# Causal masking in the forget-attention row-maximum pass: mask matmul on the tensor engine replaced by an in-place update of the key-bias row on the vector engine, with query tiles taken in descending order

A Trainium2 kernel in raw Bass, reviewed for correctness before it was run.

## The reference

~~~python
import jax, jax.numpy as jnp
from jax import lax
import numpy as np
D_MODEL = 1024
BATCH = 1
SEQ = 1024
DEPTH = 1
CHUNK = 64
N_META = 16
BLOCK = 128
HEAD_DIM = 64
SWA_WINDOW = 128
SWA_WIN_CHUNKS = SWA_WINDOW // CHUNK
SWA_Q_HEADS = 8
SWA_KV_HEADS = 2
SWA_GROUP = SWA_Q_HEADS // SWA_KV_HEADS
SWA_WIDTH = SWA_Q_HEADS * HEAD_DIM
SWA_KV_WIDTH = SWA_KV_HEADS * HEAD_DIM
FOX_HEADS = 8
FOX_WIDTH = FOX_HEADS * HEAD_DIM
RMS_EPS = 1e-6
ATTN_SCALE = HEAD_DIM ** -0.5
NEG_INF = -1e30
IN_SPLITS = (SWA_WIDTH, SWA_KV_WIDTH, SWA_KV_WIDTH, SWA_WIDTH,
             FOX_WIDTH, FOX_WIDTH, FOX_WIDTH, FOX_WIDTH, FOX_HEADS,
             D_MODEL, D_MODEL)
D_IN = sum(IN_SPLITS)
kernel_name = "hybrid_swa_sink_fox_gated_block"
def _rmsnorm(x, g):
    x32 = x.astype(jnp.float32)
    y = x32 * lax.rsqrt(jnp.mean(x32 * x32, axis=-1, keepdims=True) + RMS_EPS)
    return (y * g.astype(jnp.float32)).astype(x.dtype)
def _alibi_slopes(n):
    return jnp.exp2(-8.0 * jnp.arange(1, n + 1, dtype=jnp.float32) / n)
def _attend_with_sinks(q, k, v, bias, sinks):
    logits = jnp.einsum('bntkgd,bnckd->bnkgtc', q, k).astype(jnp.float32) * ATTN_SCALE + bias
    sink = jnp.broadcast_to(sinks.astype(jnp.float32)[:, :, None, None], logits.shape[:-1] + (1,))
    probs = jax.nn.softmax(jnp.concatenate([logits, sink], axis=-1), axis=-1)[..., :-1]
    return jnp.einsum('bnkgtc,bnckd->bntkgd', probs.astype(v.dtype), v)
def _swa_branch(q, k, v, sinks):
    b, l = q.shape[0], q.shape[1]
    s = l - N_META
    nb = s // BLOCK
    slopes = _alibi_slopes(SWA_Q_HEADS).reshape(SWA_KV_HEADS, SWA_GROUP)
    q = q.reshape(b, l, SWA_KV_HEADS, SWA_GROUP, HEAD_DIM)
    pm = jnp.arange(N_META, dtype=jnp.float32)
    dist_mm = jnp.abs(pm[:, None] - pm[None, :])
    out_m = _attend_with_sinks(q[:, None, :N_META], k[:, None, :N_META], v[:, None, :N_META],
                               -slopes[:, :, None, None] * dist_mm, sinks)
    out_m = out_m.reshape(b, N_META, SWA_WIDTH)
    qr = q[:, N_META:].reshape(b, nb, BLOCK, SWA_KV_HEADS, SWA_GROUP, HEAD_DIM)
    def band(t):
        tr = t[:, N_META:]
        prev = jnp.pad(tr, ((0, 0), (BLOCK, 0), (0, 0), (0, 0)))[:, :s]
        bnd = jnp.concatenate([prev.reshape(b, nb, BLOCK, SWA_KV_HEADS, HEAD_DIM),
                               tr.reshape(b, nb, BLOCK, SWA_KV_HEADS, HEAD_DIM)], axis=2)
        meta = jnp.broadcast_to(t[:, None, :N_META], (b, nb, N_META, SWA_KV_HEADS, HEAD_DIM))
        return jnp.concatenate([meta, bnd], axis=2)
    kr, vr = band(k), band(v)
    a = jnp.arange(BLOCK)[:, None]
    c = jnp.arange(2 * BLOCK)[None, :]
    n = jnp.arange(nb)[:, None, None]
    ci = a // CHUNK
    cj = c // CHUNK - BLOCK // CHUNK
    band_ok = (cj <= ci) & (ci - cj < SWA_WIN_CHUNKS) & (n * BLOCK - BLOCK + c >= 0)
    band_dist = jnp.abs(a - c + BLOCK).astype(jnp.float32)
    meta_dist = (N_META + n * BLOCK + a - jnp.arange(N_META)[None, None, :]).astype(jnp.float32)
    dist = jnp.concatenate([meta_dist, jnp.broadcast_to(band_dist, (nb, BLOCK, 2 * BLOCK))], axis=-1)
    ok = jnp.concatenate([jnp.ones((nb, BLOCK, N_META), dtype=bool), band_ok], axis=-1)
    bias = jnp.where(ok[:, None, None], -slopes[None, :, :, None, None] * dist[:, None, None], NEG_INF)
    out_r = _attend_with_sinks(qr, kr, vr, bias, sinks).reshape(b, s, SWA_WIDTH)
    return jnp.concatenate([out_m, out_r], axis=1)
def _fox_branch(q, k, v, log_f):
    b, l = q.shape[0], q.shape[1]
    nblk = -(-l // BLOCK)
    lp = nblk * BLOCK
    c_key = jnp.cumsum(log_f, axis=1).transpose(0, 2, 1)
    qb = jnp.pad(q, ((0, 0), (0, lp - l), (0, 0), (0, 0))).reshape(
        b, nblk, BLOCK, FOX_HEADS, HEAD_DIM).transpose(1, 0, 2, 3, 4)
    cb = jnp.pad(c_key, ((0, 0), (0, 0), (0, lp - l))).reshape(
        b, FOX_HEADS, nblk, BLOCK).transpose(2, 0, 1, 3)
    pos = jnp.arange(lp).reshape(nblk, BLOCK)
    key_pos = jnp.arange(l)
    def block(args):
        qi, ci, pi = args
        logits = jnp.einsum('bthd,bshd->bhts', qi, k).astype(jnp.float32) * ATTN_SCALE
        logits = logits + (ci[..., :, None] - c_key[:, :, None, :])
        logits = jnp.where(pi[:, None] >= key_pos[None, :], logits, NEG_INF)
        probs = jax.nn.softmax(logits, axis=-1)
        return jnp.einsum('bhts,bshd->bthd', probs.astype(v.dtype), v)
    out = lax.map(block, (qb, cb, pos))
    return out.transpose(1, 0, 2, 3, 4).reshape(b, lp, FOX_WIDTH)[:, :l]
def setup_inputs(seed: int = 0) -> dict:
    key = jax.random.key(seed)
    ks = jax.random.split(key, 12)
    f32 = jnp.float32
    x = jax.random.normal(ks[0], (BATCH, SEQ, D_MODEL), f32)
    meta_tokens = jax.random.normal(ks[1], (N_META, D_MODEL), f32)
    g_pre = 1.0 + 0.1 * jax.random.normal(ks[2], (DEPTH, D_MODEL), f32)
    w_in = jax.random.normal(ks[3], (DEPTH, D_MODEL, D_IN), f32) * D_MODEL ** -0.5
    b_forget = 3.0 + 0.5 * jax.random.normal(ks[4], (DEPTH, FOX_HEADS), f32)
    b_gate = 0.1 * jax.random.normal(ks[5], (DEPTH, 2, D_MODEL), f32)
    sinks = 0.5 * jax.random.normal(ks[6], (DEPTH, SWA_KV_HEADS, SWA_GROUP), f32)
    w_up_swa = jax.random.normal(ks[7], (DEPTH, SWA_WIDTH, D_MODEL), f32) * SWA_WIDTH ** -0.5
    w_up_fox = jax.random.normal(ks[8], (DEPTH, FOX_WIDTH, D_MODEL), f32) * FOX_WIDTH ** -0.5
    w_out = jax.random.normal(ks[9], (DEPTH, D_MODEL, D_MODEL), f32) * D_MODEL ** -0.5
    g_post = 1.0 + 0.1 * jax.random.normal(ks[10], (DEPTH, D_MODEL), f32)
    return {"x": x, "meta_tokens": meta_tokens, "g_pre": g_pre, "w_in": w_in,
            "b_forget": b_forget, "b_gate": b_gate, "sinks": sinks,
            "w_up_swa": w_up_swa, "w_up_fox": w_up_fox, "w_out": w_out, "g_post": g_post}
def reference(x, meta_tokens, g_pre, w_in, b_forget, b_gate, sinks, w_up_swa, w_up_fox, w_out, g_post):
    b = x.shape[0]
    h = jnp.concatenate([jnp.broadcast_to(meta_tokens[None].astype(x.dtype), (b, N_META, D_MODEL)), x], axis=1)
    l = h.shape[1]
    split_idx = np.cumsum(IN_SPLITS)[:-1].tolist()
    for i in range(DEPTH):
        u = _rmsnorm(h, g_pre[i])
        qa, ka, va, za, qf, kf, vf, zf, ff, ga, gf = jnp.split(u @ w_in[i], split_idx, axis=-1)
        y_swa = _swa_branch(qa.reshape(b, l, SWA_Q_HEADS, HEAD_DIM),
                            ka.reshape(b, l, SWA_KV_HEADS, HEAD_DIM),
                            va.reshape(b, l, SWA_KV_HEADS, HEAD_DIM), sinks[i]) * jax.nn.silu(za)
        log_f = jax.nn.log_sigmoid((ff + b_forget[i]).astype(jnp.float32))
        y_fox = _fox_branch(qf.reshape(b, l, FOX_HEADS, HEAD_DIM),
                            kf.reshape(b, l, FOX_HEADS, HEAD_DIM),
                            vf.reshape(b, l, FOX_HEADS, HEAD_DIM), log_f) * jax.nn.silu(zf)
        merged = (jax.nn.sigmoid(ga + b_gate[i, 0]) * (y_swa @ w_up_swa[i])
                  + jax.nn.sigmoid(gf + b_gate[i, 1]) * (y_fox @ w_up_fox[i]))
        h = h + _rmsnorm(merged @ w_out[i], g_post[i])
    return h[:, N_META:]
_drawn_inputs = setup_inputs
def setup_inputs(seed=0):
    import zlib
    import numpy as np
    out = dict(_drawn_inputs(seed))
    spreads = {}
    factors = {}
    for name, (base, spread) in spreads.items():
        noise = np.random.default_rng([zlib.crc32(name.encode()), seed]).standard_normal(out[name].shape)
        drawn = base * np.exp(spread * noise) if base else spread * noise
        out[name] = __import__('jax').numpy.asarray(drawn.astype(out[name].dtype))
    for name, factor in factors.items():
        out[name] = (out[name] * factor).astype(out[name].dtype)
    return out
~~~

## The kernel before

This version passed the check below.

Parts that the change does not touch are left out, as marked.

~~~python
from contextlib import ExitStack
import numpy as np
import concourse.bass as bass
from concourse import mybir
F32 = mybir.dt.float32
F32R = mybir.dt.float32r
BF16 = mybir.dt.bfloat16
ALU = mybir.AluOpType
ACT = mybir.ActivationFunctionType
P = 128
D_MODEL = 1024
SEQ = 1024
N_META = 16
LENGTH = SEQ + N_META
HEAD = 64
HEADS = 8
CHUNK = 64
KT = D_MODEL // P
HK = KT // 2
NQ = SEQ // P
NK = NQ + 1
BANK = 512
EPS = 1e-6
SCALE = HEAD ** -0.5
MASK = -1e30
BIG = 3e38
PAIRS = 4
W_SWA = N_META + CHUNK + P
F_LOW = 32
A_ROWS = N_META + CHUNK
HALF = N_META + BANK
COL_QA, COL_KA, COL_VA, COL_ZA = 0, 512, 640, 768
COL_QF, COL_KF, COL_VF, COL_ZF = 1280, 1792, 2304, 2816
COL_FF, COL_GA, COL_GF = 3328, 3336, 4360
TOKENS = [(0, N_META + 2 * P)] + [(N_META + 2 * P * x, 2 * P) for x in range(1, 4)]
PLAIN = [("f", 0), ("ks", 0), ("kf", 0), ("vs", 0), ("vf", 0), ("kf", 1), ("vf", 1), ("kf", 2), ("vf", 2), ("vf", 3),
         ("kf", 3)]
COUPLES = ([(("qf", x), ("qf", x + 1)) for x in (0, 2)] + [(("qs", x), ("qs", x + 1)) for x in (0, 2)]
           + [(("zs", x), ("zs", x + 1)) for x in (0, 2)] + [(("zf", x), ("zf", x + 1)) for x in (0, 2)]
           + [((b, x), (b, x + 1)) for b in ("ga", "gf") for x in (0, 2, 4, 6)])
N_COUPLES = len(COUPLES)
U_RING = 4
V_RING = 4
EARLY_CHUNKS = 12
POOL_GAINS = (3, 4, 6, 7, 8)
SLOTS_A = 4
OPS = 7
PRODUCT_BANKS = 6
SLOTS_B = 6
MAX_BANK, MAX_RING = 6, 2
MAX_START, MAX_PER_HEAD = 13, 11
S_BANKS, MS_BANKS, Y_BANKS, Y_SWA_BANK = (6, 7, 4), (0, 5), (1, 2), 3
S_RING = len(S_BANKS)
PT_RING = 6
PSWA_RING = 2
PROB_RING = 3
UP_BANK = {(0, 0, 0): 6, (0, 0, 1): 7, (1, 0, 0): 4, (1, 0, 1): 3, (0, 1, 0): 1, (0, 1, 1): 0, (1, 1, 0): 5,
           (1, 1, 1): 2}
UP_SLOTS = 3
AGAIN_RING = 3
def steepness(hh):
    return 2.0 ** -hh
def plain_steps():
# ... lines 64 to 96 left out
    for m in range(NQ + 4):
# ... lines 98 to 111 left out
        if tile:
            steps.append(dict(kind="u_norm", n=m))
        steps += [drain(x) for x in last]
        last = now
        steps += [dict(kind="split_w", entry=e) for e, turn in enumerate((1, 3, 4, 9)) if turn == m]
    steps += [drain(x) for x in last]
    sums = [("val", 0, 0), ("val", 0, 1), ("val", 0, 2), ("hi", 0), ("val", 2, 0), ("val", 2, 1), ("val", 2, 2),
            ("hi", 2), ("val", 1, 0), ("val", 1, 1), ("hi", 1), ("val", 3, 0), ("val", 3, 1), ("hi", 3), ("lo", 0),
            ("lo", 2), ("lo", 1), ("lo", 3)]
    turn = 0
    for e in range(3, len(PLAIN)):
        for c in range(4):
            ch = chunk(e, c)
# ... lines 125 to 127 left out
            steps.append(drain(ch))
            if c == 1 and e + 1 < len(PLAIN):
                steps.append(dict(kind="split_w", entry=e + 1))
            if e == 3 and c < 2:
                steps.append(dict(kind="forget", t=c))
            if e == 4 and c == 2:
                count["dve"] += 1
                steps.append(dict(kind="columns", g=count["group"], who="dve", n=count["dve"]))
                count["group"] += 1
            if e >= 5:
                for _ in range(2 if sums and sums[0][0] == "hi" else 1):
                    if sums:
                        x = sums.pop(0)
                        steps.append(dict(kind="t_" + x[0], t=x[1], x=x[2] if x[0] == "val" else 0, n=turn))
                        turn += 1
            if (e, c) in ((8, 2), (9, 3)):
                steps.append(dict(kind="load_couple", p=e - 8))
            if e == 9 and c == 1:
                steps.append(dict(kind="sums", p=0))
            if e == 9 and c in (2, 3):
                steps.append(dict(kind="prep", i=c - 2))
            if e == 10 and c in (1, 2):
                steps.append(dict(kind="prep", i=c + 1))
    assert not sums
    return steps, count
def products():
    out = []
    for p in range(N_COUPLES + 1):
        if p < N_COUPLES:
            out.append((p, "A11"))
        if p:
            out += [(p - 1, "S4"), (p - 1, "A22")]
        if p < N_COUPLES:
            out += [(p, "S2"), (p, "S1"), (p, "A12"), (p, "S3")]
    return out
def maxima_steps():
    out, n = {}, 0
    for head in range(HEADS):
        start = MAX_START + MAX_PER_HEAD * head
        todo = [(t, x, c0, w, x == len(pieces_of(t)) - 1) for t in range(NQ) for x, (c0, w) in enumerate(pieces_of(t))]
        for y, (t, x, c0, w, last) in enumerate(todo):
            out.setdefault(start + y // 2, []).append(dict(head=head, t=t, x=x, c0=c0, w=w, last=last, n=n,
                                                           final=y == len(todo) - 1))
            n += 1
    return out, n
def pieces_of(t):
    n = t + 1
    k = -(-(N_META + P * n) // BANK)
    per = sorted(n // k + (1 if x < n % k else 0) for x in range(k))
    out, at = [], 0
    for x, c in enumerate(per):
        w = P * c + (N_META if x == 0 else 0)
        out.append((at, w))
        at += w
    return out
def key_tile(q, i):
    r0 = max(BANK * q, P * i - N_META if i else 0)
    w = BANK * (q + 1) - r0
    keys = min(P, LENGTH - P * i)
    shift = r0 - (P * i - N_META)
    masked = min(P - shift, w) if shift < P else 0
    return r0, w, keys, masked, shift
def attention_steps():
    steps = []
    def score(i):
        return item("score", i)
    def trans(i):
        return item("trans", i)
    def item(kind, i):
        return dict(kind=kind, i=i, j=i // NQ, t=i % NQ)
    ITEMS = PAIRS * NQ
    units = [(j, q, i) for j in range(PAIRS) for q in range(2) for i in range(4 * q + 5)]
    per = len(units) // PAIRS
    spread = len(units) - 8
    next_item, unnormed, normed, untransposed, unvalued = 0, None, None, None, None
    closing = []
    for u, (j, q, i) in enumerate(units):
        first, last = i == 0, i == 4 * q + 4
        x = u % per
        steps.append(dict(kind="tile", j=j, q=q, i=i, u=u, first=first, last=last))
        if j + 1 < PAIRS:
            for turn, what in ((1, "load_queries"), (2, "load_z"), (3, "load_keys"), (5, "load_values")):
# ... lines 210 to 213 left out
        untransposed, normed = normed, unnormed
        if unnormed is not None:
            steps.append(item("norm", unnormed))
            unnormed = None
# ... lines 218 to 220 left out
        if u:
            pj, pq, pi = units[u - 1]
            steps.append(dict(kind="values", j=pj, q=pq, i=pi, u=u - 1, first=pi == 0, last=pi == 4 * pq + 4))
        if slot:
            steps.append(item("exp", next_item))
            unnormed = next_item
            next_item += 1
        if closing and closing[0][0] <= u:
            steps += closing.pop(0)[1]
        if unvalued is not None:
            steps.append(item("pv_swa", unvalued))
            unvalued = None
# ... lines 233 to 282 left out
def build(nc, x, meta_tokens, g_pre, w_in, b_forget, b_gate, sinks, w_up_swa, w_up_fox, w_out, g_post,
# ... lines 284 to 296 left out
    neg_c_dram = nc.dram_tensor("neg_c_dram", (HEADS, LENGTH), F32).ap()
    kd = nc.dram_tensor("k_dram", (PAIRS + 1, 2, P, LENGTH), F32).ap()
    qd = nc.dram_tensor("q_dram", (2 * PAIRS, 2, P, SEQ), F32).ap()
    vd = nc.dram_tensor("v_dram", (PAIRS + 1, LENGTH, P), F32).ap()
    zd = nc.dram_tensor("z_dram", (2 * PAIRS, P, SEQ), F32).ap()
    gd = nc.dram_tensor("g_dram", (2, KT, P, SEQ), F32).ap()
    max_dram = nc.dram_tensor("max_dram", (HEADS, NQ, P), F32).ap()
    windows = nc.dram_tensor("k_windows", (2, P, NQ, W_SWA), F32).ap()
    with ExitStack() as ctx:
        def sb(name, shape, dt=F32, on=ctx):
            return on.enter_context(nc.sbuf_tensor(name, shape, dt))
        def sem(name):
            return ctx.enter_context(nc.semaphore(name))
        PS = ctx.enter_context(nc.psum_tensor("PS", [P, 8, BANK], F32))
# ... lines 311 to 375 left out
        QA, QB, KA, KB, VF = [None] * 2, [None] * 2, [None] * 2, [None] * 2, [None] * 2
# ... lines 377 to 584 left out
        KS_USES = 16
# ... lines 586 to 591 left out
        def u_group(low, n, half):
# ... lines 593 to 598 left out
            return (uB2_lo if low else uB2_hi)[:, :, c0:c0 + P]
        def bank4(bank, r):
            return PS[:, bank, :].rearrange("p (k t) -> p k t", k=4)[:, :, 0:r]
        def bank_of(k):
# ... lines 603 to 607 left out
        VALS, TS = 10, 4
# ... lines 609 to 618 left out
        RESULT = {"A12": (0, 0), "S3": (1, 1), "S4": (0, 1), "A22": (1, 0)}
# ... lines 620 to 650 left out
        N_USES = n_use
# ... lines 652 to 657 left out
        Q_USES = 4 * 4 * 2
        Z_USES = Q_USES + 4 * 4
# ... lines 660 to 665 left out
        PER = len(units) // PAIRS
# ... lines 667 to 674 left out
        Y_SPLITS = sum(1 for st in steps_c if st["kind"] == "split_y")
        FOX_LOADS, FIRST_LOADS = 12, 12
        MAX_LOADS = 4
        ITEMS = PAIRS * NQ
        CONST_LOADS = 4
        ALL_CLEARED = 17
        T_ORDER = (0, 2, 1, 3)
# ... lines 682 to 739 left out
        def load_queries_fox(queue, j, done, t0, t1):
# ... lines 741 to 747 left out
            for h, row in enumerate((HEAD, 0)):
                queue.dma_start(QB[n][row:row + 1, h, cols].bitcast(F32),
                                max_dram[2 * j + h, t0:t1].rearrange("(o t) q -> o (t q)", o=1)).then_inc(done, 16)
        def load_keys_fox(queue, j, done, c0, c1):
            n, cols = j % 2, slice(c0, c1)
            k_hi, k_lo = (kd[1 + j, x][:, cols] for x in range(2))
# ... lines 754 to 765 left out
        def _(sp):
# ... lines 767 to 789 left out
            def load_queries(j, half):
# ... lines 791 to 794 left out
                sp.dma_start(QBs[Q0, :, cols].bitcast(F32), q_lo).then_inc(q_swa_loaded[half], 16)
            def load_maxima(head):
                if head:
                    sp.wait_ge(max_scored, n_maxima // HEADS * head)
                    sp.wait_ge(max_reduced, n_maxima // HEADS * head)
                else:
                    stage_b_stored(sp, 8)
# ... lines 802 to 805 left out
                for part in (Q0, Q1):
                    sp.dma_start(max_q[part].bitcast(F32), qd[PAIRS + j, 0][half]).then_inc(max_loaded, 16)
                for x, part in enumerate((Q0, Q1)):
                    sp.dma_start(max_k[part].bitcast(F32), kd[1 + j, x][half]).then_inc(max_loaded, 16)
                sp.dma_start(max_c[:, :], neg_c_dram[head:head + 1, :].to_broadcast([P, LENGTH])
                             ).then_inc(max_c_loaded, 16)
# ... lines 812 to 826 left out
            with nc.allow_non_contiguous_dma(reason="small constants"):
# ... lines 828 to 879 left out
                for i, (p, name) in enumerate(prods):
# ... lines 881 to 917 left out
                    if i == MAX_START + MAX_PER_HEAD * (HEADS - 1) + 7:
                        sp.wait_ge(max_reduced, n_maxima)
                        sp.wait_ge(max_scored, n_maxima)
                        sp.wait_ge(windows_stored, 16 * 8)
                        for x, rows_ in enumerate((Q0, Q1)):
                            sp.dma_start(kk_s[rows_].bitcast(F32), windows[x].rearrange(
                                "(g r) t w -> r g t w", g=2)).then_inc(swa_loaded, 16)
                    elif (p, name) == (N_COUPLES - 2, "S4"):
                        stage_b_stored(sp, Q_USES)
                        sp.wait_ge(op_ready, len(prods))
                        for half in range(2):
                            load_queries(0, half)
# ... lines 930 to 950 left out
                stage_b_stored(sp, N_USES)
                sp.wait_ge(product_done, len(prods))
                sp.wait_ge(consumed, consumed_n)
                load_z(0)
                sp.wait_ge(folded, n_fold)
                for st in steps_c:
# ... lines 957 to 977 left out
                    elif kind == "score" and st["t"] % 4 == 3 and st["j"] + 1 < PAIRS:
                        sp.wait_ge(ms_filled, st["ms"] + 1)
                        load_queries(st["j"] + 1, st["t"] // 4)
                sp.wait_ge(tile_done, 2 * len(units))
                sp.wait_ge(ms_filled, den_ms[2 * PAIRS - 2] + 1)
                load_tanh(0)
# ... lines 984 to 1005 left out
        def _(pool):
            def prep_low(i):
                p, name = prods[i]
                pool.wait_ge(op_hi_ready, i + 1)
                nc.gpsimd.tensor_tensor(ops[:, i % OPS, 1], op_source(p, name), ops[:, i % OPS, 0].bitcast(F32),
                                        ALU.subtract).then_inc(op_ready, 1)
            def split_up(d):
                s = d % UP_SLOTS
                pool.wait_ge(up_hi_ready, d + 1)
                nc.gpsimd.tensor_tensor(up_lo[s][:, :, :], up_raw[s][:, :, :], up_hi[s][:, :, :].bitcast(F32),
                                        ALU.subtract).then_inc(up_ready, 1)
            for st in steps_a:
                kind = st["kind"]
                if kind == "split_w":
# ... lines 1020 to 1022 left out
                    if PLAIN[e][0] == "f":
                        cols = slice(0, HEADS)
                        nc.gpsimd.tensor_tensor(w_forget[:, :, F_LOW:F_LOW + HEADS], raw[:, s, :, cols],
                                                w_forget[:, :, cols].bitcast(F32),
                                                ALU.subtract).then_inc(w_ready, 1)
                    else:
                        nc.gpsimd.tensor_tensor(w_plain[:, t, 1], raw[:, s], w_plain[:, t, 0].bitcast(F32),
                                                ALU.subtract).then_inc(w_ready, 1)
                elif kind == "u_square" and st["n"] in POOL_GAINS:
                    n = st["n"]
# ... lines 1033 to 1297 left out
        def _(dve):
            chain = [0]
            def link(ins):
                chain[0] += 1
                ins.then_inc(dve_chain, 1)
# ... lines 1303 to 1308 left out
            def weight_sums(p, part):
# ... lines 1310 to 1318 left out
                elif part == 1:
                    dve.wait_ge(sums_ready, 4 * p + 1)
                    nc.vector.tensor_tensor(s2, s1, a11, ALU.subtract).then_inc(sums_ready, 1)
                elif part == 2:
                    nc.vector.tensor_tensor(s3, a11, a21, ALU.subtract).then_inc(sums_ready, 1)
                else:
                    dve.wait_ge(sums_ready, 4 * p + 2)
                    nc.vector.tensor_tensor(s4, a12, s2, ALU.subtract).then_inc(sums_ready, 1)
            nc.vector.memset(stat[:, :, :], 1.0).then_inc(cleared, 1)
            nc.vector.memset(f_ones[:, :], 1.0).then_inc(cleared, 1)
# ... lines 1329 to 1333 left out
            for st in steps_a:
# ... lines 1335 to 1357 left out
                elif kind == "u_lo":
# ... lines 1359 to 1362 left out
                    nc.vector.tensor_tensor(u_group(True, n, half), bank4(g % U_RING, r),
                                            u_group(False, n, half).bitcast(F32),
                                            ALU.subtract).then_inc(u_ready, 1)
                elif kind == "drain":
                    ch = st["ch"]
# ... lines 1368 to 1375 left out
                    elif "use" in st:
# ... lines 1377 to 1380 left out
                        nc.vector.tensor_tensor(stage_a[:, n % SLOTS_A, 0:ch["w"]], src, hi.bitcast(F32),
                                                ALU.subtract).then_inc(low_ready, 1)
                    else:
                        done = sum(1 for g in group_owner if g < values_before[ch["entry"]])
# ... lines 1385 to 1387 left out
                elif kind == "values":
                    for g in st["groups"]:
                        if g["who"] == "dve":
                            n, w = g["use"], P * len(g["tiles"])
                            r = N_META if len(g["tiles"]) == 1 else P
                            stage_a_free(dve, n)
                            dve.wait_ge(transposed, g["g"] + 1)
# ... lines 1395 to 1400 left out
                elif kind == "forget" and st["t"] == 0:
# ... lines 1402 to 1410 left out
                    nc.vector.scalar_tensor_tensor(out=f_e[:, :], in0=f_x[:, :], scalar=-1.0, in1=f_x[:, :],
                                                   op0=ALU.mult, op1=ALU.max).then_inc(f_step, 1)
                    link(nc.vector.tensor_scalar(f_x[:, :], f_x[:, :], -1.0, 0.0, ALU.mult, ALU.max))
                elif kind == "forget":
                    dve.wait_ge(f_back, 2)
                    link(nc.vector.tensor_tensor(f_x[:, :], f_x[:, :], f_e[:, :], ALU.add))
                    nc.vector.tensor_tensor_scan(neg_c_rows[:, :], f_ones[:, :], f_x[:, :], 0.0, ALU.mult,
                                                 ALU.add).then_inc(neg_c_ready, 1)
                elif kind == "t_val":
                    t, x = st["t"], st["x"]
                    v = t_val[t][:, :, :]
                    if (t, x) == (0, 0):
                        dve.wait_ge(u_ready, 2 * NK)
                        dve.wait_ge(neg_c_stored, 16)
                        dve.wait_ge(group_freed["dve"], columns_freed)
                    if t == 1:
                        dve.wait_ge(t_val_ready, 2)
                    if t == 3:
                        dve.wait_ge(t_val_ready, 3)
                    first, op, second, last = {
                        (0, 0): (B12[0], ALU.subtract, B11[0], False), (0, 1): (v, ALU.add, B12[1], False),
                        (0, 2): (v, ALU.subtract, B11[1], True),
                        (2, 0): (B22[0], ALU.subtract, B12[0], False), (2, 1): (v, ALU.add, B22[1], False),
                        (2, 2): (v, ALU.subtract, B12[1], True),
                        (1, 0): (t_val[2][:, :, :], ALU.add, B11[0], False), (1, 1): (v, ALU.add, B11[1], True),
                        (3, 0): (B21[0], ALU.subtract, t_val[1][:, :, :], False), (3, 1): (v, ALU.add, B21[1], True)}[t, x]
                    a, b = (z.bitcast(F32) if z.dtype == F32R else z for z in (first, second))
                    ins = nc.vector.tensor_tensor(v, a, b, op)
                    if last:
                        ins.then_inc(t_val_ready, 1)
                    else:
                        link(ins)
                elif kind == "t_lo":
                    t = st["t"]
                    dve.wait_ge(t_hi_ready, TS)
                    nc.vector.tensor_tensor(t_lo[t][:, :, :], t_val[t][:, :, :], t_hi[t][:, :, :].bitcast(F32),
                                            ALU.subtract).then_inc(t_ready, 1)
                elif kind == "sums":
                    for part in range(4):
                        weight_sums(st["p"], part)
            def reduce_maxima(i):
                for st in maxima.get(i, []):
                    head, t, x, w, n = st["head"], st["t"], st["x"], st["w"], st["n"]
                    j, g = head // 2, head % 2
                    if t == 0:
                        dve.wait_ge(max_c_loaded, 16 * (head + 1))
                        if j >= 2:
                            dve.wait_ge(max_rounded, j - 1)
                    dve.wait_ge(max_scored, n + 1)
                    if x:
                        dve.wait_ge(max_reduced, n)
                    elif n >= 2:
                        dve.wait_ge(max_reduced, n - 1)
                    dst = neg_max_fox[:, j % 2, g, t:t + 1] if st["last"] else piece_max[:, n % 3:n % 3 + 1]
                    nc.vector.tensor_tensor_reduce(junk[:, n % 2, 0:w], PS[:, MAX_BANK + n % MAX_RING, 0:w],
                                                   max_c[:, st["c0"]:st["c0"] + w], -1.0,
                                                   piece_max[:, (n - 1) % 3:(n - 1) % 3 + 1] if x else BIG,
                                                   ALU.add, ALU.min, dst).then_inc(max_reduced, 1)
                    if st["final"] and g:
                        dve.wait_ge(max_reduced, n + 1)
                        if j >= 2:
                            dve.wait_ge(max_turned, j - 1)
                        nc.vector.tensor_copy(neg_max_r[:, j % 2, :],
                                              neg_max_fox[:, j % 2].rearrange("p g t -> p (g t)")
                                              ).then_inc(max_rounded, 1)
            for part in range(4):
                weight_sums(1, part)
            for i, (p, name) in enumerate(prods):
                if p == N_COUPLES - 1 and name in ("A12", "S3"):
                    dve.wait_ge(product_done, i)
                    for h, part in ((0, Q1), (1, Q0)):
                        if name == "A12":
                            nc.vector.memset(QB[0][part, h, :].bitcast(F32), 0.0).then_inc(halves_ready[0], 1)
                        else:
                            nc.vector.memset(KB[0][part, h, :].bitcast(F32), 1.0).then_inc(halves_cleared, 1)
                elif (p, name) == (N_COUPLES - 1, "S1"):
                    dve.wait_ge(op_ready, len(prods))
                    nc.vector.memset(QBs[Q1].bitcast(F32), 0.0).then_inc(halves_cleared, 1)
                elif (p, name) == (N_COUPLES - 1, "S4"):
                    dve.wait_ge(product_done, i)
                    for h, part in ((0, Q1), (1, Q0)):
                        nc.vector.memset(QB[1][part, h, :].bitcast(F32), 0.0).then_inc(halves_ready[1], 1)
                if name == "S2":
                    if p == 0:
                        stage_a_stored(dve, count_a["stage"])
                    if p:
                        dve.wait_ge(folded, fold_n[p - 1, "S4"])
                    dve.wait_ge(e1_ready, p + 1)
# ... lines 1499 to 1529 left out
                if kind[0] == "q":
# ... lines 1531 to 1533 left out
                    nc.vector.scalar_tensor_tensor(out=stage_b[:, (n + 1) % SLOTS_B, :], in0=src,
                                                   scalar=q_column(kind, r["j"]), in1=hi.bitcast(F32), op0=ALU.mult,
                                                   op1=ALU.subtract).then_inc(finished, 1)
                elif kind[0] == "z":
                    dst = stage_b[:, n % SLOTS_B, :].bitcast(F32)
# ... lines 1539 to 1541 left out
            for st in steps_c:
                kind = st["kind"]
                if kind == "load_z" and st["j"] == 1:
                    dve.wait_ge(product_done, len(prods))
                    for h, part in ((0, Q1), (1, Q0)):
                        nc.vector.memset(KB[1][part, h, :].bitcast(F32), 1.0).then_inc(halves_cleared, 1)
# ... lines 1548 to 1621 left out
                elif kind == "split_y":
                    s, cols = st["s"], slice(BANK * st["c0"], BANK * st["c1"])
                    dve.wait_ge(y_hi_ready, st["n"] + 1)
                    nc.vector.tensor_tensor(y_lo[:, s, cols], y[:, s, cols], y_hi[:, s, cols].bitcast(F32),
                                            ALU.subtract).then_inc(y_split, 1)
            for st in steps_d:
                kind = st["kind"]
# ... lines 1629 to 1636 left out
                elif kind == "merge":
# ... lines 1638 to 1640 left out
                    nc.vector.scalar_tensor_tensor(out=m_lo[:, d, tok], in0=tanh_g[:, (2 * d + c) % 4, 0, :],
                                                   scalar=0.5, in1=m_hi[:, d, tok].bitcast(F32), op0=ALU.mult,
                                                   op1=ALU.subtract).then_inc(m_ready, 1)
                elif kind == "split_out":
                    k = st["k"]
                    dve.wait_ge(wo_hi_ready, k + 1)
                    lo, rw, hi = ((wo_lo[:, k, :], wo_raw[:, k, :], wo_hi[:, k, :]) if k < HK else
                                  (wo_lo_late[:, k - HK, :], wo_raw_late[:, k - HK, :], wo_hi_late[:, k - HK, :]))
                    nc.vector.tensor_tensor(lo, rw, hi.bitcast(F32), ALU.subtract).then_inc(wo_ready, 1)
                elif kind == "out":
                    n = st["n"]
# ... lines 1652 to 1687 left out
        def _(pe):
            def three(dst, hi_w, lo_w, hi, lo, first, last):
                pe.matmul(dst, hi_w, hi, start=first, stop=False)
                pe.matmul(dst, hi_w, lo, start=False, stop=False)
# ... lines 1692 to 1698 left out
            for st in steps_a:
# ... lines 1700 to 1712 left out
                elif kind == "project":
# ... lines 1714 to 1721 left out
                    for k in range(KT):
                        hi, lo = u_part(False, k, t0, w), u_part(True, k, t0, w)
                        if st["name"][0] == "f":
                            if k:
                                pe.matmul(dst[0:HEADS], w_forget[:, k - 1, 0:HEADS], u_part(True, k - 1, t0, w),
                                          start=False, stop=False)
                            if k == KT - 1:
                                pe.matmul(dst[0:HEADS], w_forget[:, k, 0:HEADS], lo, start=False, stop=False)
                            ins = pe.matmul(dst[0:F_LOW + HEADS], w_forget[:, k, :], hi,
                                            start=k == 0, stop=k == KT - 1)
# ... lines 1732 to 1735 left out
                elif kind == "values":
                    pe.wait_ge(*drained[last_chunk[st["entry"]]])
                    for g in st["groups"]:
                        free_bank_of(g["g"])
                        for x, i in enumerate(g["tiles"]):
                            r = min(P, LENGTH - P * i)
                            ins = pe.transpose(PS[0:r, g["g"] % V_RING, x * P:(x + 1) * P], v_t[:, P * i:P * i + r],
# ... lines 1743 to 1746 left out
                    free_bank_of(st["g"])
                    for i in range(NK):
                        r = min(P, LENGTH - P * i)
                        ins = pe.transpose(PS[0:r, st["g"] % V_RING, i * HEADS:(i + 1) * HEADS],
                                           neg_c_rows[:, P * i:P * i + r], ident[0:HEADS, 0:HEADS])
                    ins.then_inc(transposed, 1)
            def denominators(st):
                f, k = 2 * st["j"] + st["q"], st["ms"]
                for h in range(2):
                    pe.wait_ge(*acc_free[2 * unit_of[st["j"], st["q"], 4 * st["q"] + 4] + h])
                ms_wait(pe, k)
                for h in range(2):
                    ins = pe.matmul(PS[h * HEAD:(h + 1) * HEAD, MS_BANKS[k % 2], :], ones[:, :],
                                    acc[:, f % 2, h, :], start=True, stop=True)
                ins.then_inc(ms_filled, 1)
            for i, (p, name) in enumerate(prods):
                pe.wait_ge(op_ready, i + 1)
                if i == 0:
                    for who in ("act", "dve"):
                        pe.wait_ge(group_freed[who], count_a[who])
                elif i == 1:
                    pe.wait_ge(t_ready, TS)
                elif i == 4:
                    pe.wait_ge(chunk_drained, count_a["plain"])
                    pe.wait_ge(low_ready, count_a["high"])
                elif i >= PRODUCT_BANKS:
                    pe.wait_ge(*product_freed(*prods[i - PRODUCT_BANKS]))
                hi, lo = u_operand(name)
                for k in range(HK):
                    ins = three(product(p, name), ops[:, i % OPS, 0, k, :], ops[:, i % OPS, 1, k, :], hi[:, k, :],
                                lo[:, k, :], k == 0, k == HK - 1)
                ins.then_inc(product_done, 1)
                if i in turns:
                    j = turns[i]
                    pe.wait_ge(max_rounded, j + 1)
                    pe.transpose(PS[0:2 * NQ, MAX_BANK, 0:P], neg_max_r[:, j % 2, :].bitcast(F32),
                                 ident[:, :]).then_inc(max_turned, 1)
                for st in maxima.get(i, []):
                    head, t, n, w, c0 = st["head"], st["t"], st["n"], st["w"], st["c0"]
                    if t == 0:
                        pe.wait_ge(max_loaded, 16 * MAX_LOADS * (head + 1))
                        if head and head % 2 == 0:
                            pe.wait_ge(max_copied, head // 2)
                    if n >= MAX_RING:
                        pe.wait_ge(max_reduced, n - MAX_RING + 1)
                    bank = PS[:, MAX_BANK + n % MAX_RING, :]
                    ins = pe.matmul(bank[:, 0:w], max_q[:, t * P:(t + 1) * P], max_k[:, c0:c0 + w], start=True,
                                    stop=not st["last"])
                    if st["last"]:
                        ins = pe.matmul(bank[:, w - P:w], ident_b, causal, start=False, stop=True)
                    ins.then_inc(max_scored, 1)
            for st in steps_c:
                kind = st["kind"]
                if kind == "score":
                    i, j, t, k = st["i"], st["j"], st["t"], st["ms"]
                    tok = slice(t * P, (t + 1) * P)
                    if i == 0:
                        pe.wait_ge(swa_loaded, 16 * 2)
                        pe.wait_ge(halves_cleared, 1)
                        pe.wait_ge(folded, n_fold)
                    pe.wait_ge(q_swa_loaded[t // 4], 48 * (j + 1))
                    ms_wait(pe, k)
                    bank = PS[:, MS_BANKS[k % 2], :]
                    for g in range(2):
                        dst = bank[:, g * W_SWA:(g + 1) * W_SWA]
                        pe.matmul(dst, QAs[:, g, tok], kk_s[:, g, t, :], start=True, stop=False)
                        ins = pe.matmul(dst, QBs[:, g, tok], kk_s[:, g, t, :], start=False, stop=True)
                    ins.then_inc(ms_filled, 1)
                elif kind == "tile":
                    j, q, i, u = st["j"], st["q"], st["i"], st["u"]
                    n = j % 2
                    r0, w, keys, masked, shift = key_tile(q, i)
                    tok, kk = slice(r0, r0 + w), slice(P * i, P * i + keys)
                    if u == 0:
                        pe.wait_ge(max_reduced, n_maxima)
                        pe.wait_ge(max_copied, PAIRS)
                        pe.wait_ge(folded, fold_n[N_COUPLES - 1, "U2"])
                    if (j, q, i) == (0, 0, 0):
                        pe.wait_ge(fox_first, 16 * FIRST_LOADS)
                        pe.wait_ge(halves_cleared, 3)
                    elif i == 0 and q == (0 if j else 1):
                        pe.wait_ge(fox_loaded[j], 16 * (FOX_LOADS if j else 10))
                        pe.wait_ge(halves_cleared, 3 + 2 * n)
                    for h in range(2):
                        x = 2 * u + h
                        dst = PS[0:keys, S_BANKS[x % S_RING], 0:w]
                        if x >= S_RING:
                            pe.wait_ge(fox_exp, x - S_RING + 1)
                        pe.matmul(dst, KA[n][:, h, kk], QA[n][:, h, tok], start=True, stop=False)
                        ins = pe.matmul(dst, KB[n][:, h, kk], QB[n][:, h, tok], start=False, stop=not masked)
                        if not masked:
                            ins.then_inc(tile_done, 1)
                    if masked:
                        for h in range(2):
                            pe.matmul(PS[0:keys, S_BANKS[(2 * u + h) % S_RING], 0:masked], causal[:, 0:keys],
                                      ident_b[:, shift:shift + masked], start=False, stop=True).then_inc(tile_done, 1)
                elif kind == "values":
                    j, q, i, u = st["j"], st["q"], st["i"], st["u"]
                    f = 2 * j + q
                    r0, w, keys, masked, shift = key_tile(q, i)
                    c0 = r0 - BANK * q
                    if u == 0:
                        pe.wait_ge(folded, n_fold)
                    if st["first"] and f >= 2:
                        pe.wait_ge(fox_y, f - 1)
                    for h in range(2):
                        x = 2 * u + h
                        pe.wait_ge(fox_exp, x + 1)
                        ins = pe.matmul(PS[h * HEAD:(h + 1) * HEAD, Y_BANKS[f % 2], c0:c0 + w],
                                        VF[j % 2][0:keys, i, h * HEAD:(h + 1) * HEAD],
                                        p_fox[0:keys, x % PT_RING, 0:w], start=st["first"], stop=st["last"])
                    ins.then_inc(fox_valued, 1)
                elif kind == "den":
# ... lines 1860 to 1889 left out
            for st in steps_d:
                kind = st["kind"]
                if kind == "up":
# ... lines 1893 to 1898 left out
                    if d < 2:
                        pe.wait_ge(fox_exp, 2 * len(units))
                        pe.wait_ge(swa_y, ITEMS)
                        pe.wait_ge(y_split, (5, Y_SPLITS - 1 + c)[b])
# ... lines 1903 to 1935 left out
_INS = ["x", "meta_tokens", "g_pre", "w_in", "b_forget", "b_gate", "sinks", "w_up_swa", "w_up_fox", "w_out",
# ... lines 1937 to 1955 left out
def kernel(**inputs):
# ... lines 1957 to 1962 left out
    for name, a in data.items():
        arrays[f"in_{name}_dram"] = a
        args.append(nc.dram_tensor(f"in_{name}_dram", a.shape, mybir.dt.from_np(a.dtype), kind="ExternalInput").ap())
    args.append(nc.dram_tensor("out_dram", (1, SEQ, D_MODEL), F32, kind="ExternalOutput").ap())
# ... lines 1967 to 1969 left out
~~~

## The change

The row-maximum pass used an extra accumulating matmul of `ident_b` and `causal` for every query tile, to mask the diagonal block of the scores. The change removes those 64 matmuls from the tensor engine and folds the mask into the broadcast bias `max_c`, which the vector reduction already adds. Query tiles now run from last to first, so a diagonal block that has been masked lies beyond every column that later tiles of the same head read. A `first` flag replaces `t == 0` for the once-per-head waits.

~~~diff
--- before.py
+++ after.py
@@ -163,11 +163,12 @@
 def maxima_steps():
     out, n = {}, 0
     for head in range(HEADS):
         start = MAX_START + MAX_PER_HEAD * head
-        todo = [(t, x, c0, w, x == len(pieces_of(t)) - 1) for t in range(NQ) for x, (c0, w) in enumerate(pieces_of(t))]
+        todo = [(t, x, c0, w, x == len(pieces_of(t)) - 1) for t in reversed(range(NQ))
+                for x, (c0, w) in enumerate(pieces_of(t))]
         for y, (t, x, c0, w, last) in enumerate(todo):
-            out.setdefault(start + y // 2, []).append(dict(head=head, t=t, x=x, c0=c0, w=w, last=last, n=n,
+            out.setdefault(start + y // 2, []).append(dict(head=head, t=t, x=x, c0=c0, w=w, last=last, n=n, first=y == 0,
                                                            final=y == len(todo) - 1))
             n += 1
     return out, n
 def pieces_of(t):
@@ -1451,12 +1452,17 @@
             def reduce_maxima(i):
                 for st in maxima.get(i, []):
                     head, t, x, w, n = st["head"], st["t"], st["x"], st["w"], st["n"]
                     j, g = head // 2, head % 2
-                    if t == 0:
+                    if st["first"]:
                         dve.wait_ge(max_c_loaded, 16 * (head + 1))
                         if j >= 2:
                             dve.wait_ge(max_rounded, j - 1)
+                    if st["last"]:
+                        diagonal = max_c[:, st["c0"] + w - P:st["c0"] + w]
+                        if n:
+                            dve.wait_ge(max_reduced, n)
+                        link(nc.vector.tensor_tensor(diagonal, diagonal, causal, ALU.subtract))
                     dve.wait_ge(max_scored, n + 1)
                     if x:
                         dve.wait_ge(max_reduced, n)
                     elif n >= 2:
@@ -1782,20 +1788,17 @@
                     pe.transpose(PS[0:2 * NQ, MAX_BANK, 0:P], neg_max_r[:, j % 2, :].bitcast(F32),
                                  ident[:, :]).then_inc(max_turned, 1)
                 for st in maxima.get(i, []):
                     head, t, n, w, c0 = st["head"], st["t"], st["n"], st["w"], st["c0"]
-                    if t == 0:
+                    if st["first"]:
                         pe.wait_ge(max_loaded, 16 * MAX_LOADS * (head + 1))
                         if head and head % 2 == 0:
                             pe.wait_ge(max_copied, head // 2)
                     if n >= MAX_RING:
                         pe.wait_ge(max_reduced, n - MAX_RING + 1)
                     bank = PS[:, MAX_BANK + n % MAX_RING, :]
-                    ins = pe.matmul(bank[:, 0:w], max_q[:, t * P:(t + 1) * P], max_k[:, c0:c0 + w], start=True,
-                                    stop=not st["last"])
-                    if st["last"]:
-                        ins = pe.matmul(bank[:, w - P:w], ident_b, causal, start=False, stop=True)
-                    ins.then_inc(max_scored, 1)
+                    pe.matmul(bank[:, 0:w], max_q[:, t * P:(t + 1) * P], max_k[:, c0:c0 + w], start=True,
+                              stop=True).then_inc(max_scored, 1)
             for st in steps_c:
                 kind = st["kind"]
                 if kind == "score":
                     i, j, t, k = st["i"], st["j"], st["t"], st["ms"]
~~~

## The check

The check is the build for the chip, then a run in the instruction-level simulator with its race detector on. The run must end, and the outputs must be finite and agree with the reference within bounds. The ways it can end:

A. it passes
B. a data race: two accesses to the same memory (SBUF, PSUM or DRAM) that nothing orders, a PSUM bank conflict among them
C. a semaphore race: a wait that different increments can meet, or an increment or clear that is not ordered with a wait and can change what the wait sees
D. deadlock or hang: instructions wait on each other for ever, whether the build finds the cycle, the simulator stops, or the run times out
E. NaN or inf turns up in an output or on the way
F. wrong values: finite, but they differ from the reference by more than the check allows
G. a read of memory that was never written or still holds another tile's data, or an access out of bounds
H. the build refuses the kernel: no space, an operand or instruction that the hardware rules do not allow, or a check of the builder such as low-precision accumulation
I. the chip stops the program with an error

## The review, before the run

**Order of tiles and columns.** Per head there are 3+2+2+2+2+1+1+1 = 14 pieces, so `n_maxima` stays 112 and each head still takes seven product turns. For t=7 the pieces are (0,272), (272,384), (656,384), and the masked columns are 912:1040. For t=6 the pieces end at 912 and the mask covers 784:912. No later tile reads a masked column, and earlier pieces of the same tile end before the diagonal. Safe.

**`max_c` hazards.**
- The load is awaited at `first` with `16 * (head + 1)`.
- `dve.wait_ge(max_reduced, n)` waits for all earlier reductions before the in-place write. They sit earlier in the same queue, so there is no cycle.
- The write goes through `link`. Its tail is not shown, but the `t_val` and `forget` chains depend on it waiting for `dve_chain`. The Trainium skill's VectorE page says program order alone does not protect a same-engine read after write, so that wait matters.
- The reload for the next head waits on `max_reduced` at `14 * head`. Each reduction follows its linked diagonal write, so the DMA is ordered after both.

**`causal` on a new reader.** The old PE code read it in the first maximum turn with no dedicated wait there, so PE already knew it was written. The first diagonal write is at n=2, after DVE has waited for `max_scored` 1 and 2. The write of `causal` is therefore ordered transitively. Later PE accesses are reads.

**PSUM banks 6 and 7.** There is now one matmul per piece with `start=True, stop=True`. The ring wait `n - MAX_RING + 1` is unchanged. The `max_copied` guard moves with `first`, so the transpose in `MAX_BANK` stays protected. `max_scored` still rises once per piece.

**Other flags.** `final` now falls on t=0, the last piece issued, and `max_rounded` follows `max_reduced >= n + 1`. `neg_max_fox` is indexed by t, so its layout is independent of order. `piece_max` still chains through n-1. `turns` is out of view; it needs `final` or fixed turns, and both survive the reversal.

**Shapes and dtypes.** The diagonal and `causal` are both [128,128]. A bf16 or fp32 second input is legal. An F32R view would depart from the kernel's habit of bitcasting, which is a small build risk.

**Sign of the mask: the least trusted place.** The old path added `ident_b.T @ causal` to PSUM. The later score tiles still add `causal[:, 0:keys]` times `ident_b`. In both, the product must be hugely negative at future keys. With an identity `ident_b` and the file's `MASK = -1e30`, `causal` holds -1e30 there.

The reduction takes the minimum of -(PS + max_c), starting from `BIG`. `max_c` carries `neg_c`, which enters with the same sign as the scores. Preserving the old result therefore requires `max_c + causal`.

The new line is `link(nc.vector.tensor_tensor(diagonal, diagonal, causal, ALU.subtract))`. With a negative `causal`, the bias becomes about +1e30 at future keys, and the minimum becomes about -1e30. Only row 127 of each tile has no future key in its block.

That value goes through `max_dram` into the `QB` row, and the score tile adds it to every key of the query. All exponentials underflow to 0, the denominator is 0, and normalising gives inf or 0 times inf. A wrong stabiliser would normally cancel, but one of 1e30 cannot.

Subtraction is right only if `causal` is stored positive and `ident_b` is a negated identity. The definitions are not shown. The names and `MASK` point the other way, although a deliberate `subtract` leaves real room for that layout. A correct sign would close everything else and the kernel would pass.

Chances: A 0.35, B 0.04, C 0.02, D 0.03, E 0.45, F 0.06, G 0.01, H 0.03, I 0.01.

Forecast: E.

## The result

The version produced NaN or inf.

~~~text
NonfiniteError: den_row has 65024 nonfinite elements, 99.21875%
~~~

## The repair

A later version passed the same check. Against the failing version:

~~~diff
--- before.py
+++ after.py
@@ -1455,19 +1455,19 @@
                     j, g = head // 2, head % 2
                     if st["first"]:
                         dve.wait_ge(max_c_loaded, 16 * (head + 1))
                         if j >= 2:
                             dve.wait_ge(max_rounded, j - 1)
                     if st["last"]:
                         diagonal = max_c[:, st["c0"] + w - P:st["c0"] + w]
                         if n:
                             dve.wait_ge(max_reduced, n)
-                        link(nc.vector.tensor_tensor(diagonal, diagonal, causal, ALU.subtract))
+                        link(nc.vector.tensor_tensor(diagonal, diagonal, causal, ALU.add))
                     dve.wait_ge(max_scored, n + 1)
                     if x:
                         dve.wait_ge(max_reduced, n)
                     elif n >= 2:
                         dve.wait_ge(max_reduced, n - 1)
                     dst = neg_max_fox[:, j % 2, g, t:t + 1] if st["last"] else piece_max[:, n % 3:n % 3 + 1]
                     nc.vector.tensor_tensor_reduce(junk[:, n % 2, 0:w], PS[:, MAX_BANK + n % MAX_RING, 0:w],
                                                    max_c[:, st["c0"]:st["c0"] + w], -1.0,
                                                    piece_max[:, (n - 1) % 3:(n - 1) % 3 + 1] if x else BIG,
~~~

## Why

**The fault.** The diagonal mask is applied to the bias row with the wrong sign: `link(nc.vector.tensor_tensor(diagonal, diagonal, causal, ALU.subtract))`. The mask therefore raises the future keys where it should push them down.

**What the earlier version did.** It added the mask in PSUM with `ins = pe.matmul(bank[:, w - P:w], ident_b, causal, start=False, stop=True)`. With an identity `ident_b` this adds `causal` to the scores. `MASK = -1e30` names the value, so future keys of the diagonal block stood near -1e30. The score tiles of the later pass still mask by addition, with `causal[:, 0:keys]` and `ident_b`.

**The arithmetic.**
- The reduction forms -(PS + `max_c`) through the scale -1.0 and `ALU.add`, then takes `ALU.min`, starting from `BIG` or the previous piece. The correct result is the negated row maximum.
- With the subtraction, `max_c` becomes about +1e30 at future keys. The negated sum there is about -1e30, and the minimum takes it.
- In a diagonal block of 128 keys, query row r has 127 - r future keys. Rows 0 to 126 have at least one and get -1e30. Row 127 has none and keeps its proper value.
- That number travels through `max_dram` into a row of `QB` (`QB[n][row:row + 1, h, cols]`). The matching halves of `KB` are set to 1.0, so each score of the query receives about -1e30.
- Every exponential of such a query is then 0, and so is the sum that `denominators` builds from `acc`. A zero sum is itself finite. The message places the nonfinite values in `den_row`, whose writer is left out; most likely it is a reciprocal of that zero sum.

**The count in the message.** The `denominators` matmuls fill 128 partitions by 512 columns, which is 65536 values. The 512 columns are four query tiles, and one query per tile survives, so 4 × 128 = 512 values stay finite. 65536 - 512 = 65024, and 127/128 is 99.21875%. Both figures match the tool's line.

**The repair.** One token changes: `ALU.subtract` becomes `ALU.add`. Future keys then hold about -1e30, their negation is about +1e30, and the minimum ignores them. This is a cure: the masked maximum is again the one the addition in PSUM gave, and the repaired version passed the same check.

**What had no part in it.** The reversed tile order, the `first` flag, the `max_reduced` wait before the in-place write and the removal of the second matmul all remain unchanged in the version that passed.

**Not settled.** The definitions of `causal` and `ident_b` and the instruction that writes `den_row` are left out above. The passing repair settles that `causal` must be added. That the nonfinite values are reciprocals of zero is inferred.

## On a chip

The fault would do harm on a chip too: it is plain arithmetic in a value the kernel computes, and VectorE works in fp32, where 1e30 is an ordinary finite number, so 127 of 128 queries would lose every forget-attention weight. This rests on the code and on the Trainium skill's VectorE page for the fp32 computation; no chip run is shown.

## The review in hindsight

The forecast was right, and so was the cause. The deciding step was to trace the mask's sign along two paths: the removed matmul added `causal` to the scores, and `max_c` "enters with the same sign as the scores", so the result can only be kept by `max_c + causal`. The review then followed -1e30 through `max_dram` and `QB` to a zero denominator. Its remark that only row 127 of each tile has no future key gives exactly the 127/128 in the message.

Its remaining doubt, a positive `causal` with a negated `ident_b`, could not be excluded from the lines printed above, since both definitions are left out. The names and `MASK = -1e30` already spoke against it, so 0.35 for a pass was generous. It did not name `den_row`, whose instruction is left out. The conclusions of the ordering arguments for `max_c`, `causal` and the PSUM ring agree with the result: the repaired version keeps those lines and passed with the race detector on.

## What to carry to other kernels

When a mask moves from one operand to another, for instance from an accumulating matmul to a bias row, write out the whole expression before and after with the mask's signed value, including any scale of -1 and the switch from maximum to minimum. A stabilising maximum of softmax forgives small errors because they cancel, but a mask constant that leaks into it drives every exponential of the row to zero, as here, or to overflow if its sign is the other one. In a nonfinite report, compare the fraction with the geometry of the mask: 127/128 here points at every row of the diagonal block that has a future key.
